# A change to a kernel

A Trainium2 kernel in raw Bass. Each change is traced through the code before it is run; then its result is given, and at the end why.

## The inputs

From the reference program:

~~~python
D_MODEL = 1024
BATCH = 1
SEQ = 256
DEPTH = 2
PLE_DIM = 256
SC_WIDTH = 512
SC_CONV = 3
GLA_HEADS = 4
GLA_DK = 64
GLA_DV = 128
GLA_GATE_RANK = 16
GLA_TAU = 16.0
GLA_CHUNK = 64
MLA_HEADS = 4
MLA_NOPE = 128
MLA_ROPE = 64
MLA_V = 128
MLA_Q_RANK = 256
MLA_KV_RANK = 128
ROPE_THETA = 10000.0
Q_BLOCK = 128
N_GROUPS = 8
EXPERTS_PER_GROUP = 8
N_EXPERTS = N_GROUPS * EXPERTS_PER_GROUP
TOP_K = 2
EXPERT_HIDDEN = 256
MOE_BLOCK = 128
DN_ALPHA = (2 * DEPTH) ** 0.25
DN_BETA = (8 * DEPTH) ** -0.25
LN_EPS = 1e-5
RMS_EPS = 1e-6
GLA_QK = GLA_HEADS * GLA_DK
GLA_VW = GLA_HEADS * GLA_DV
MLA_QK = MLA_NOPE + MLA_ROPE
MLA_VW = MLA_HEADS * MLA_V
IN_SPLIT_SIZES = (SC_WIDTH, SC_WIDTH, SC_WIDTH,
                  GLA_QK, GLA_QK, GLA_VW, GLA_GATE_RANK, GLA_VW,
                  MLA_Q_RANK, MLA_KV_RANK, MLA_ROPE,
                  D_MODEL, D_MODEL, D_MODEL)
BR_WIDTH = SC_WIDTH + GLA_VW + MLA_VW
kernel_name = "hybrid_conv_gla_mla_hmoe_deepnorm"
~~~

The reference program's inputs, by name, type and shape:

~~~text
x: float32 [1, 256, 1024]
p: float32 [2, 1, 256, 256]
positions: int32 [1, 256]
ln0_g: float32 [1024]
ln0_b: float32 [1024]
w_in: float32 [2, 1024, 6608]
w_conv: float32 [2, 3, 512]
w_gla_gate: float32 [2, 16, 256]
b_gla_gate: float32 [2, 256]
gla_norm_g: float32 [2, 128]
mla_q_norm_g: float32 [2, 256]
mla_kv_norm_g: float32 [2, 128]
w_uq: float32 [2, 256, 768]
w_ukv: float32 [2, 128, 1024]
w_br: float32 [2, 1536, 1024]
w_o: float32 [2, 1024, 1024]
ln1_g: float32 [2, 1024]
ln1_b: float32 [2, 1024]
w_grp: float32 [2, 1024, 8]
b_grp: float32 [2, 8]
w_exp: float32 [2, 1024, 8, 8]
b_exp: float32 [2, 8, 8]
w_gate: float32 [2, 64, 1024, 256]
w_up: float32 [2, 64, 1024, 256]
w_down: float32 [2, 64, 256, 1024]
ln2_g: float32 [2, 1024]
ln2_b: float32 [2, 1024]
w_ple_gate: float32 [2, 1024, 1024]
b_ple_gate: float32 [2, 1024]
w_ple_up: float32 [2, 256, 1024]
ln3_g: float32 [2, 1024]
ln3_b: float32 [2, 1024]
~~~

## The kernel

This version passes the check below. Parts that the changes do not touch are left out, as marked.

~~~python
from contextlib import ExitStack
import numpy as np
import concourse.bass as bass
from concourse import mybir
F32 = mybir.dt.float32
I32 = mybir.dt.int32
U32 = mybir.dt.uint32
ALU = mybir.AluOpType
ACT = mybir.ActivationFunctionType
AX = mybir.AxisListType
D, SEQ, DEPTH, PLE = 1024, 256, 2, 256
T, K = SEQ // 128, D // 128
SC, GH, DK, DV, LR, CH = 512, 4, 64, 128, 16, 64
TAU = 16.0
MH, NOPE, ROPE, MV, QR, KVR = 4, 128, 64, 128, 256, 128
NG, EPG, NE, HID = 8, 8, 64, 256
# ... lines 17 to 19 left out
NLG = NG + NE
# ... lines 21 to 28 left out
RING = 12
SLOT = 2048
GROUPS = NE // 4
OVER = 16
ALLG = GROUPS + OVER // 4
ROUND = 2
JOBS = ["xT0_lo", "xT0_hi", "xT1_lo", "xT1_hi", "lat", "grP", "gqk", "vecT", "glr", "z", "latT", "krT", "gvQ",
        "gvR", "qn", "qr", "kn", "vv", "ktT", "ab", "qrT", "AT", "sc0", "kv0", "kv2", "sc1", "cxP", "cxQ", "pT0", "pT1",
        "glao", "uT", "yc", "none", "none"]
DVE_STEPS = ["xs_rv_ready", "first_r", "ws_rv_ready", "vg_ready", "rs_ready", "xs_cx_ready", "ws_cx_ready", "t2_cx_ready",
             "t4_cx_ready", "u_ready", "x1_half"]
BRANCHES = ("a", "c", "b")
BROW = {"a": 0, "b": 1, "c": 2}
for _b in BRANCHES:
    JOBS += [f"gate_{_b}P", f"gate_{_b}Q", f"br_{_b}0", f"br_{_b}1"]
    if _b == "a":
        JOBS += ["ybT"]
JOBS += ["mT0_lo", "mT0_hi", "mT1_lo", "mT1_hi", "wo00", "wo01", "wo10", "wo11", "x1T0_lo", "x1T0_hi", "none", "none", "logit0", "x1T1_lo", "x1T1_hi", "none",
         "none", "rank", "none", "none", "none", "none", "acc0", "acc1"]
JOBS += ["pu0", "pTr", "x2T0_hi", "pu1", "pg00", "x2T0_lo", "x2T1_hi", "pg10", "none", "x2T1_lo", "pg11", "none",
         "none", "pg01", "none", "none"]
assert len(JOBS) % 4 == 0
JOBS_OF = [len([j for j in JOBS[p::4] if j != "none"]) for p in range(4)]
UNITS = ["lat0", "lat1", "gr0", "gr1", "gqk0", "gqk1", "gv0", "gv1", "uq", "ukv", "ab0", "ab1", "ac0", "ac1",
         "ax0", "ax1"]
for _b in BRANCHES:
    UNITS += [f"gate_{_b}00", f"gate_{_b}10", f"gate_{_b}11", f"gate_{_b}01", f"wbr_{_b}0", f"wbr_{_b}1"]
UNITS += ["wo_00", "wo_01", "wo_10", "wo_11", "ln1"]
MOE0 = len(UNITS)
MOE_UNITS = ALLG * 12
TAIL = ["p", "pup", "pgw00", "pgw01", "pgw10", "pgw11", "bple", "ln2", "ln3"]
TAIL0 = MOE0 + MOE_UNITS
# ... lines 61 to 66 stand in the diff
    order, last, landings, over_landings, layers = list(range(RING)), {}, {}, {}, []
    last[order[-1]], landings[order[-1]] = 0, 1
    for L in range(DEPTH):
        r = [order[(MOE0 + i) % RING] for i in range(RING)]
        gate = [[EARLY + 5, r[0], r[1], r[2]], [EARLY + 1, EARLY + 2, SIG, MERGED]]
        up = [[r[3], r[4], EARLY, EARLY + 3], r[7:11]]
        down = [[EARLY + 4, r[5], r[6], LATE], [r[11], XSLOT, r[6], LATE]]
        slots = [order[q % RING] for q in range(MOE0)]
        for s in range(ALLG):
            slots += gate[s % 2] + up[s % 2] + down[s % 2]
        slots += [r[0], r[1], r[2], r[3], r[4], r[5], r[7], r[8], r[9]]
        prev, land, over = [], [], []
        for i in range(RING, SLOTS):
            last[i] = None
        for q, slot in enumerate(slots):
            prev.append(last.get(slot))
            last[slot] = 1 + L * PER_LAYER + q
            table = over_landings if MOE0 + 12 * MID <= q < MOE0 + 12 * (MID + OVERG) else landings
            table[slot] = table.get(slot, 0) + 1
            land.append(landings.get(slot, 0))
            over.append(over_landings.get(slot, 0))
        carried = order[-1]
        order = [r[10], r[11], r[6], r[0], r[1], r[2], r[3], r[4], r[5], r[7], r[8], r[9]]
        layers.append(dict(slots=slots, prev=prev, land=land, over=over, carried=carried))
    return layers
PLAN = plan()
SMALL_LOADS = 17
IDLE = {"first LayerNorm": 3, "first x": 1, "first xT": 1, "router": 0, "second LayerNorm": 6}
ROUND_LINKS, OVER_LINKS, TABLE_LINKS = 0, 0, 15
PAIRS = (MID - 2) // 2
def build(nc, a):
    ctx = ExitStack()
    with ctx:
        def sb(name, shape, dt=F32):
            return ctx.enter_context(nc.sbuf_tensor(name, shape, dt))
        def sem(name):
            return ctx.enter_context(nc.semaphore(name))
        ring = sb("ring", [128, RING, SLOT])
        x = sb("x", [128, T, D])
        xT = sb("xT", [128, K, SEQ])
        ident = sb("ident", [128, 128])
        gmask = sb("gmask", [128, 128], I32)
        smask = sb("smask", [128, 128])
        tri = sb("tri", [128, 128])
        ones = sb("ones", [128, 128])
        iota = sb("iota", [128, NE])
        iota32m = sb("iota32m", [128, 7])
# ... lines 114 to 151 left out
        merged = v2(oM, T, D)
# ... lines 153 to 222 left out
        NR = 4 * (ALLG + 1)
# ... lines 224 to 226 left out
        nov = v2(area(NE), NE)
        cum = v2(area(NE), NE)
        ov = v2(area(4 * OVER), 4, OVER)
        cnt = v2(area(NE), NE)
# ... lines 231 to 235 left out
        hT = pads[:, 1536:1792].rearrange("p (c n) -> p c n", c=2)
# ... lines 237 to 249 left out
        ps = ctx.enter_context(nc.psum_tensor("ps", [128, 8, 512], F32))
        full = [sem(f"job_full{p}") for p in range(4)]
        free = [sem(f"job_free{p}") for p in range(4)]
        landed = [sem(f"landed{i}") for i in range(SLOTS)]
        over_landed = [sem(f"over_landed{i}") for i in range(SLOTS)]
        ring_free = sem("ring_free")
# ... lines 256 to 263 left out
        consts, ident_ready = sem("consts"), sem("ident_ready")
        dve_chain, act_chain = sem("dve_chain"), sem("act_chain")
        pool_chain = sem("pool_chain")
        ev = {n: sem(n) for n in (
            "lat_squares lat_normed kr_ready zabs_ready lnz_ready "
            "bcum_ready exps_ready gla_in_ready ktF_ready qr_ready "
            "ya_ready max0_ready exp0_ready "
            "soft0_ready max1_ready exp1_ready soft1_ready o_squares "
            "xp0_ready xp_ready xp_high_ready gmax_ready gexp_ready dtop_ready etop_ready asg0_ready asg_ready over_ready table_ready "
            "alpha_ready acc_begun router_sums_ready "
            "first_rv silu_ready_rs cs_ready ang_ready").split()}
        dve_steps = sem("dve_steps")
        for n in DVE_STEPS:
            ev[n] = dve_steps
        ws_ready, xs_ready = sem("weight_sums"), sem("x_sums")
        rv_full, rv_read = sem("rv_products"), sem("rv_products_read")
        cx_full, cx_read = sem("cx_products"), sem("cx_products_read")
        product_full, product_read = sem("product_full"), sem("product_read")
        branch_full, branch_read = sem("branch_products"), sem("branch_products_read")
        branch_ws, ys_ready = sem("branch_weight_sums"), sem("y_sums")
        sig_ready = sem("sig_ready")
        gate_summed, merged_ready = sem("gate_summed"), sem("merged_ready")
        sig_used, pgs_sig = sem("sig_used"), sem("ple_sigmoid")
        P_ready, gathered, xg_a, xg_d = sem("P_ready"), sem("gathered"), sem("xg_by_act"), sem("xg_by_dve")
        pwt_full, pwt_ready = sem("pwt_full"), sem("pwt_ready")
# ... lines 289 to 295 stand in the diff
        power_in, power_out = sem("power_in"), sem("power_out")
        eps_added, mixed = sem("eps_added"), sem("mixed")
        first_rank, second_logits, first_P = sem("first_rank"), sem("second_logits"), sem("first_P")
        gathered_low = sem("gathered_low")
        weights_ready = sem("weights_ready")
        def bank(p, i=0):
            return 2 * (p % 4) + i
        def job(name):
            n = JOBS.index(name)
            return n % 4, len([j for j in JOBS[n % 4:n:4] if j != "none"])
        def pair(name):
            p = job(name)[0]
            return ps[:, 2 * p:2 * p + 2, :].rearrange("p a b -> p (a b)")
        def half(name, i):
            return ps[:, 2 * job(name)[0] + i, :]
        def wait_full(eng, name, L):
            p, i = job(name)
            eng.wait_ge(full[p], L * JOBS_OF[p] + (i + 1))
        def wait_free(eng, name, L):
            p, i = job(name)
            eng.wait_ge(free[p], L * JOBS_OF[p] + (i + 1))
        def wait_read(eng, name, L):
            p, i = job(name)
            eng.wait_ge(free[p], L * JOBS_OF[p] + (i + 2))
        def unit_pos(name):
            return UNITS.index(name) if name in UNITS else TAIL0 + TAIL.index(name)
        def slot_ap(i):
            if i < RING:
                return ring[:, i, :]
            if i == XSLOT:
                return x.rearrange("p t d -> p (t d)")
            o = slot0 + SLOT * (i - RING)
            return S[:, o:o + SLOT]
        def unit(name, L):
            return slot_ap(PLAN[L]["slots"][unit_pos(name)])
        def wait_unit(eng, name, L):
            q = unit_pos(name)
            eng.wait_ge(landed[PLAN[L]["slots"][q]], 16 * PLAN[L]["land"][q])
        def wait_ln3(eng, L):
            if L:
                wait_unit(eng, "ln3", L - 1)
            else:
                eng.wait_ge(landed[PLAN[0]["carried"]], 16)
# ... lines 339 to 354 left out
        def power(L, what, t=0):
# ... lines 356 to 359 left out
        def _(sp):
            def issue(q, L, src, dst):
                wait_slot(q, L)
                sp.dma_start(dst, src).then_inc(landed[PLAN[L]["slots"][q]], 16)
            def wait_slot(q, L):
                slot, prev = PLAN[L]["slots"][q], PLAN[L]["prev"][q]
                if prev is not None:
                    sp.wait_ge(ring_free, prev + 1)
                elif slot == XSLOT:
                    once(sp, "xp_high_ready", L)
                    once(sp, "acc_begun", L)
                elif slot == SIG:
                    sp.wait_ge(sig_used, 6 * L + 6)
                elif slot == MERGED:
                    wait_full(sp, "mT1_hi", L)
                elif slot in (EARLY + 1, EARLY + 2):
                    sp.wait_ge(sig_used, 6 * L + 6)
                elif slot == EARLY + 5:
                    wait_full(sp, "ybT", L)
                elif slot >= RING:
                    reader = unit_pos("wbr_b1" if slot == LATE else f"gate_{BRANCHES[-1]}01")
                    sp.wait_ge(ring_free, 1 + L * PER_LAYER + reader + 1)
            def w_rows(w, L, r0, nk, c0, nc_):
                return w[L:L + 1, r0:r0 + 128 * nk, c0:c0 + nc_].rearrange("l (k p) n -> p (l k) n", p=128)
            def rows_unit(q, L, w, r0, nk, c0, nc_):
                dst = slot_ap(PLAN[L]["slots"][q])[:, 0:nk * nc_].rearrange("p (k n) -> p k n", k=nk)
                issue(q, L, w_rows(w, L, r0, nk, c0, nc_), dst)
            def small_loads(L):
# ... lines 388 to 402 left out
                sp.dma_start(br[:, NG:NLG], a["b_exp"][L:L + 1, :].to_broadcast([128, NE])).then_inc(small, 16)
# ... lines 404 to 408 left out
            for L in range(DEPTH):
                for q, name in enumerate(UNITS):
                    if q == 4:
                        if L == 0:
                            sp.dma_start(slot_ap(PLAN[0]["carried"]), a["ln0"].rearrange("g d -> (g d)").unsqueeze(0)
                                         .to_broadcast([128, 2 * D])).then_inc(landed[PLAN[0]["carried"]], 16)
# ... lines 415 to 423 left out
                    elif name.startswith("gate_"):
                        c0 = C_GATE + D * BROW[name[5]] + 512 * int(name[6])
# ... lines 426 to 430 left out
                    elif name == "ln1":
                        issue(q, L, a["ln1"][L:L + 1, :, :].rearrange("l g d -> l (g d)")
                              .to_broadcast([128, 2 * D]), slot_ap(PLAN[L]["slots"][q]))
                def load(q, n, experts, arrived, step=None, skipped=0):
                    slot, w = PLAN[L]["slots"][q + n], (a["w_gate"], a["w_up"], a["w_down"])[n // 4]
                    if skipped:
                        sp.wait_ge(ring_free, PLAN[L]["prev"][q + n] + 1 - skipped)
                    elif step is None:
                        wait_slot(q + n, L)
                    else:
                        sp.wait_ge(ring_free, step + (PLAN[L]["prev"][q + n] + 1))
                    alone(sp)
                    src = w[bass.ds(experts[n % 4], 1), :, :]
                    src = src.rearrange("e (p k) n -> p (e k n)", k=K) if n < 8 else \
                        src.rearrange("e (p c) n -> p (e c n)", c=2)
                    sp.dma_start(slot_ap(slot), src).then_inc(arrived[slot], 16)
                def load_part(m, part, g=None, skipped=0):
                    s = m if m < MID else m + OVERG
                    if g is None:
                        experts = [L * NE + 4 * m + j for j in range(4)]
                    else:
                        experts = [g * 8 + (L * NE + 4 * m + j) for j in range(4)]
                    for n in part:
                        load(MOE0 + 12 * s, n, experts, landed, None if g is None else g * 24, skipped)
                GATE, UP, GATE_UP, DOWN_LO, DOWN_HI = range(4), range(4, 8), range(8), range(8, 10), range(10, 12)
                def load_pairs(m):
                    with sp.Fori(0, PAIRS) as g:
                        for uu in range(2):
                            load_part(m + uu, GATE_UP, g)
                            load_part(m + uu - 1, DOWN_HI, g)
                            load_part(m + uu, DOWN_LO, g)
                load_part(0, range(12))
                load_part(1, GATE_UP)
                load_part(1, DOWN_LO)
                load_pairs(2)
                once(sp, "over_ready", L)
                alone(sp)
                n_over = sp.value_load(oe[0:1, OVER:OVER + 1], min_val=0, max_val=OVER)
                with sp.If(n_over > 0):
                    load_part(MID - 1, DOWN_HI)
                    once(sp, "table_ready", L)
                    alone(sp)
                    with sp.Fori(0, OVERG // 2) as g:
                        for uu in range(2):
                            es = [sp.value_load(oe[0:1, bass.ds(g * 8 + (4 * uu + j), 1)], min_val=0, max_val=NE - 1)
                                  for j in range(4)]
                            for n in range(12):
                                load(MOE0 + 12 * (MID + uu), n, [e + L * NE for e in es], over_landed, g * 24)
                    load_part(MID, GATE_UP)
                with sp.Else():
                    load_part(MID, GATE_UP, None, 12 * OVERG)
                    load_part(MID - 1, DOWN_HI)
                    sp.sem_inc(ring_free, 12 * OVERG)
                    for q in range(MOE0 + 12 * MID, MOE0 + 12 * (MID + OVERG)):
                        sp.sem_inc(over_landed[PLAN[L]["slots"][q]], 16)
                load_part(MID, DOWN_LO)
                load_pairs(MID + 1)
# ... lines 488 to 495 stand in the diff
                        issue(q, L, a[name][L:L + 1, :, :].rearrange("l g d -> l (g d)")
                              .to_broadcast([128, 2 * D]), slot_ap(PLAN[L]["slots"][q]))
                    elif name == "p":
                        rows_unit(q, L, a["p"], 0, T, 0, PLE)
                    elif name == "pup":
                        rows_unit(q, L, a["w_ple_up"], 0, 2, 0, D)
                    elif name.startswith("pgw"):
                        rows_unit(q, L, a["w_ple_gate"], 512 * int(name[4]), 4, 512 * int(name[3]), 512)
                    elif name == "bple":
                        issue(q, L, a["b_ple_gate"][L:L + 1, :].to_broadcast([128, D]),
                              slot_ap(PLAN[L]["slots"][q])[:, 0:D])
            for t in range(T):
                for n in range(2):
                    sp.wait_ge(out_half, 2 * t + n + 1)
                    sp.dma_start(a["out"][0, 128 * t:128 * t + 128, 512 * n:512 * n + 512],
                                 x[:, t, 512 * n:512 * n + 512]).then_inc(out_done, 16)
            sp.wait_ge(out_done, 16 * 2 * T)
        @block.gpsimd
        def _(pool):
            for sm in (*free, x_ready):
                pool.sem_inc(sm, 1)
            n = 1
            def c(ins):
                nonlocal n
                n += 1
# ... lines 521 to 551 left out
            pool.iota(iota[:, :], [[1, NE]], base=0, channel_multiplier=0, allow_small_or_imprecise_dtypes=True)
# ... lines 553 to 569 left out
        def _(pe):
            mm = pe.matmul
# ... lines 572 to 575 left out
            def fm(name, units, L, nk=K, rhs=None, release=True):
# ... lines 577 to 582 left out
                for m in range(4):
                    for k in range(nk):
                        ins = mm(out[:, m * SEQ:m * SEQ + SEQ], w[k // per][:, k % per, m * 128:m * 128 + 128],
# ... lines 586 to 591 left out
            def tm_tile(name, units, L, ncols, t):
# ... lines 593 to 597 left out
                for k in range(K):
                    ins = mm(half(name, t)[:, 0:ncols], xT[:, k, 128 * t:128 * t + 128], w[k // 4][:, k % 4, :],
# ... lines 600 to 611 left out
            def flush(ins):
                if pending[0]:
                    ins.then_inc(ring_free, pending[0])
                    pending[0] = 0
            def product(out, lhsT, rhs, more=False, signal=None):
                last = lhsT.shape[1] - 1
                for k in range(last + 1):
                    ins = mm(out, lhsT[:, k, :], rhs[:, k, :], start=(k == 0 and not more), stop=(k == last),
                             skip_group_check=True)
# ... lines 621 to 629 left out
            def keep_clock(out, n):
                for _ in range(n):
                    mm(out, ident[:, :], ident[:, :].unsqueeze(1).to_broadcast([128, out.shape[1], 128]), start=True, stop=True)
# ... lines 633 to 648 left out
            def tm_quarter(name, unit_names, lhsT, L, t, n, between=None):
                start_job(name, L)
                for k in range(K):
# ... lines 652 to 655 left out
                    ins = mm(half(name, 0), lhsT[:, k, 128 * t:128 * t + 128], w[:, k % 4, :],
# ... lines 657 to 663 left out
            keep_clock(ps[:, 7, :].rearrange("p (a n) -> p a n", a=4), IDLE["first LayerNorm"])
            pe.wait_ge(pre_vec, 16)
            pe.transpose(ps[:, 6, 0:16], ln0rows, ident[0:16, 0:16]).then_inc(ln0_full, 1)
            keep_clock(ps[:, 7, :].rearrange("p (a n) -> p a n", a=4), IDLE["first x"])
            transposes_of_x("xT", 0, 0, 0)
            pe.wait_ge(lnT_ready, 1)
            keep_clock(ps[:, 7, :].rearrange("p (a n) -> p a n", a=4), IDLE["first xT"])
            for L in range(DEPTH):
# ... lines 672 to 693 left out
                for k in range(K):
                    j, n = k % 4, (LR if k == K - 1 else 32)
                    ins = mm(pair("glr")[32 * j:32 * j + n, 0:SEQ], wl[:, LR * k:LR * k + n], xT[:, k, :],
# ... lines 697 to 702 left out
                for i in range(2):
                    ins = mm(pair("z")[:, i * SEQ:i * SEQ + SEQ], wgg[:, i * 128:i * 128 + 128], glrT,
# ... lines 705 to 739 left out
                for h in range(MH):
                    for k in range(2):
                        ins = mm(pair("qn")[:, h * SEQ:h * SEQ + SEQ], wuq[:, k, h, 0:NOPE], cqT[:, k, :],
# ... lines 743 to 748 left out
                for t in range(T):
                    for k in range(2):
                        ins = mm(half("qr", t)[:, 0:MH * ROPE], cqT[:, k, 128 * t:128 * t + 128],
# ... lines 752 to 756 left out
                for h in range(MH):
                    ins = mm(pair("kn")[:, h * SEQ:h * SEQ + SEQ], wukv[:, h, 0:NOPE], ckvT, start=True, stop=True)
                end_job("kn", ins)
                start_job("vv", L)
                for t in range(T):
                    ins = mm(half("vv", t), ckvT[:, 128 * t:128 * t + 128], wukv[:, :, NOPE:NOPE + MV],
# ... lines 763 to 774 left out
                end_job("ktT", mm(half("ktT", 1)[:, 0:2 * NLG], ones[:, :], router_sums, start=True, stop=True))
# ... lines 776 to 788 left out
                for t in range(T):
                    for h in range(GH):
                        o = (t * GH + h) * 128
                        ins = mm(pair("AT")[:, o:o + 128], ke[:, h // 2, 128 * t:128 * t + 128],
                                 qpad[:, h, 128 * t:128 * t + 128], start=True, stop=True)
                end_job("AT", ins)
                def scores(name, t, nkeys):
                    start_job(name, L)
                    for h in range(MH):
                        o = h * nkeys
                        mm(pair(name)[:, o:o + nkeys], qnT[:, h, 128 * t:128 * t + 128], knT[:, h, 0:nkeys],
                           start=True, stop=False)
                        ins = mm(pair(name)[:, o:o + nkeys], qrT[:, h // 2, 128 * t:128 * t + 128],
# ... lines 802 to 808 left out
                def increments(name, chunks):
                    start_job(name, L)
                    for c in chunks:
                        p0, t = 64 * (c % 2), c // 2
                        for i in range(2):
                            ins = mm(half(name, c % 2)[:, i * 256:i * 256 + 256], kt[p0:p0 + 64, t, i, :],
# ... lines 815 to 857 left out
                for t in range(T):
                    for h in range(GH):
                        o = half("glao", t)[:, h * 128:h * 128 + 128]
                        ins = mm(o, ATm[:, t, h, :], vg[:, t, h * 128:h * 128 + 128], start=True, stop=True,
                                 skip_group_check=True)
                        for cc in range(2):
                            c = 2 * t + cc
                            if c:
                                ins = mm(o[64 * cc:64 * cc + 64, :], qpad[:, h, 64 * c:64 * c + 64],
                                         St[:, c - 1, h // 2, (h % 2) * 128:(h % 2) * 128 + 128],
                                         start=False, stop=True, skip_group_check=True)
# ... lines 869 to 880 left out
                for h in range(MH):
                    o = h * SEQ
                    ins = mm(pair("yc")[:, o:o + SEQ], vm[:, 0, h * 128:h * 128 + 128], pT0[:, h, :],
                             start=True, stop=True, skip_group_check=True)
                    if h == 0:
                        flush(ins)
                    ins = mm(pair("yc")[:, o + 128:o + 256], vm[:, 1, h * 128:h * 128 + 128], pT1[:, h, :],
                             start=False, stop=True, skip_group_check=True)
# ... lines 889 to 1001 left out
                def logits(t, n):
# ... lines 1003 to 1006 left out
                    for k in range(4 * n, 4 * n + 4):
                        ins = mm(out[:, 0:NLG], x1T[t][:, k, :], wr[:, k, :], start=(k == 0), stop=(k == K - 1))
# ... lines 1009 to 1014 left out
                def rank_of_first_tile():
# ... lines 1016 to 1018 left out
                    mm(r[:, 0:NE], tri[:, :], asg[:, 0, :], start=True, stop=True, skip_group_check=True)
                    mm(r[:, NE:3 * NE], ones[:, :], asg[:, 0, :].unsqueeze(1).to_broadcast([128, 2, NE]),
                       start=False, stop=False, skip_group_check=True).then_inc(first_rank, 1)
# ... lines 1022 to 1030 left out
                def begin_acc(t):
# ... lines 1032 to 1034 left out
                    for n in range(2):
                        if t == 1:
                            if n == 0:
                                once(pe, "x1_half", L)
                            else:
                                pe.wait_ge(xfinal, xT_turn(L, 1, t))
                                pe.sem_inc(ring_free, pending[0])
                                pending[0] = 0
                        ins = mm(half(f"acc{t}", n), alpha_ident, x[:, t, 512 * n:512 * n + 512],
                                 start=True, stop=True, skip_group_check=True)
# ... lines 1045 to 1052 left out
                def gather_of_first_tile():
# ... lines 1054 to 1056 left out
                    for k in range(K):
                        mm(ps[:, k // 4, (k % 4) * 128:(k % 4) * 128 + 128], xT[:, k, 0:128], Psel[0][:, 0, :],
                           start=(k % 4 == 0), stop=False, skip_group_check=True)
                def gather_of_second_tile(c):
                    pe.wait_ge(P_ready, c)
                    once(pe, "xp_ready", L)
                    for k in range(K):
                        if k == 4:
                            once(pe, "xp_high_ready", L)
                        ins = mm(ps[:, k // 4, (k % 4) * 128:(k % 4) * 128 + 128], xT[:, k, 128:256], Psel[0][:, 1, :],
                                 start=False, stop=True, skip_group_check=True)
# ... lines 1068 to 1071 left out
                keep_clock(ps[:, 7, :].rearrange("p (a n) -> p a n", a=4), IDLE["router"])
                once(pe, "asg_ready", L)
                r = half("rank", 0)
                mm(r[:, NE:2 * NE], tri[:, :], asg[:, 1, :], start=False, stop=True, skip_group_check=True)
                end_job("rank", mm(r[:, 2 * NE:3 * NE], ones[:, :], asg[:, 1, :], start=False, stop=True,
                                   skip_group_check=True))
                pe_release(1)
                begin_acc(1).then_inc(ev["acc_begun"], 1)
                def slot_of(s, n, arrived, count, step):
                    q = MOE0 + 12 * s + n
                    turn = 16 * PLAN[L][count][q]
                    slot = PLAN[L]["slots"][q]
                    pe.wait_ge(arrived[slot], turn if isinstance(step, int) else step * (16 if n < 10 else 32) + turn)
                    return slot_ap(slot)
                def gather(c, pb):
                    pe.wait_ge(P_ready, c)
                    for k in range(K):
                        for t in range(T):
                            ins = mm(ps[:, k // 4, (k % 4) * 128:(k % 4) * 128 + 128], xT[:, k, 128 * t:128 * t + 128],
# ... lines 1091 to 1097 left out
                def gate_up(s, arrived, count, step=0, first=False, between=None, taken=None):
                    for i in range(2):
                        w = [slot_of(s, 4 * i + j, arrived, count, step).rearrange("p (k n) -> p k n", k=K)
                             for j in range(4)]
                        for k in range(K):
                            if taken is not None and i == 0 and k % 4 == 0:
                                pe.wait_ge(xg_a if k == 0 else xg_d, taken)
                            for j in range(4):
                                ins = mm(ps[32 * j:32 * j + 32, 2, i * 256:i * 256 + 256],
                                         xgT[:, k, 32 * j:32 * j + 32], w[j][:, k, :],
                                         start=(k == 0), stop=(k == K - 1))
                                if i == 0 and k == 0 and j == 0 and not first:
                                    ins.then_inc(ring_free, 1)
                                if i == 1 and k == K - 1 and j == 2:
                                    ins.then_inc(ring_free, 3)
                        if i == 0:
                            ins.then_inc(ring_free, 4)
                            if between is not None:
                                between()
                    ins.then_inc(h_full, 1)
                def hidden_transposes(c):
                    pe.wait_ge(h_ready, c)
                    for cc in range(2):
                        ins = pe.transpose(ps[:, 3, 128 * cc:128 * cc + 128], hperm[:, cc, :], ident[:, :])
                        if cc == 0:
                            ins.then_inc(ring_free, 1)
                    ins.then_inc(ht_full, 1)
                def weight_transposes(c, pb):
                    pe.wait_ge(ht_ready, c)
                    pe.wait_ge(weights_ready, c)
# ... lines 1128 to 1143 stand in the diff
                    for t in range(T):
                        for n in range(2):
                            if t == 0 and n == 1:
                                if ends:
                                    p_transposes()
                                pe.wait_ge(y_high, c)
                            ins = mm(half(f"acc{t}", n), PwT[:, 128 * t:128 * t + 128],
                                     ysb[:, n * 512:n * 512 + 512], start=False, stop=True, skip_group_check=True)
                            if alone_behind and t == 0 and n == 0:
                                ins.then_inc(ring_free, 1)
                        if t == 0 and ends:
                            end_job("acc0", ins)
                    if ends:
                        end_job("acc1", ins)
                    else:
                        ins.then_inc(combined, 1)
                def p_transposes():
                    start_job("pTr", L)
                    wait_unit(pe, "p", L)
                    pin = unit("p", L)[:, 0:T * PLE].rearrange("p (t n) -> p t n", t=T)
                    for i in range(2):
                        for t in range(T):
                            o = i * SEQ + t * 128
                            ins = pe.transpose(pair("pTr")[:, o:o + 128], pin[:, t, i * 128:i * 128 + 128], ident[:, :])
                    end_job("pTr", ins)
                def section(s0, ends):
                    c0 = L * ALLG + s0
                    first = s0 == 0
                    def turn(uu, c, step, last=False):
                        gather(c + 2, (uu + 1) % 2)
                        hidden_transposes(c + 1)
                        gather_taken(c + 2)
                        weight_transposes(c + 1, uu % 2)
                        down(s0 + uu, landed, "land", step)
                        if last:
                            def between():
                                combine(c + 1)
                            gate_up(s0 + uu + 1, landed, "land", step, between=between)
                        else:
                            gate_up(s0 + uu + 1, landed, "land", step)
                            combine(c + 1)
                    if first:
                        gather_of_second_tile(c0 + 1)
                        wait_read(pe, "rank", L)
                    else:
                        gather(c0 + 1, 0)
                    gate_up(s0, landed, "land", first=True, taken=c0 + 1)
                    with pe.Fori(0, PAIRS) as g:
                        for uu in range(2):
                            turn(uu, g * 2 + (c0 + uu), g)
# ... lines 1194 to 1200 stand in the diff
                alone(pe)
                n_over = pe.value_load(oe[0:1, OVER:OVER + 1], min_val=0, max_val=OVER)
                with pe.If(n_over > 0):
                    with pe.Fori(0, OVERG // 2) as g:
                        for uu in range(2):
                            c = g * 2 + (L * ALLG + MID + uu + 1)
                            gather(c, 0)
                            gather_taken(c)
                            gate_up(MID + uu, over_landed, "over", g, first=True)
                            hidden_transposes(c)
                            weight_transposes(c, 0)
                            down(MID + uu, over_landed, "over", g)
                            combine(c, True)
                with pe.Else():
                    pe.drain()
                    for sm in (gathered_low, gathered, pwt_full, h_full, ht_full, y_low, y_full, combined):
                        pe.sem_inc(sm, OVERG)
                section(MID + OVERG, True)
                def ple_up(n, t):
                    if t == 0:
                        start_job(f"pu{n}", L)
                    w = unit("pup", L).rearrange("p (k n) -> p k n", k=2)
                    for k in range(2):
                        ins = mm(half(f"pu{n}", t), pT[:, k, 128 * t:128 * t + 128],
                                 w[:, k, n * 512:n * 512 + 512], start=(k == 0), stop=(k == 1))
# ... lines 1226 to 1248 left out
        def _(act):
# ... lines 1250 to 1253 left out
            def copy_out(name, L, dst, src):
                wait_full(act, name, L)
                done(name, act.copy(dst, src))
# ... lines 1257 to 1277 left out
            for L in range(DEPTH):
# ... lines 1279 to 1379 left out
                def take_gather(c):
                    act.wait_ge(gathered_low, c)
                    act.copy(xgT[:, 0:4, :].rearrange("p k n -> p (k n)"), ps[:, 0, :]).then_inc(xg_a, 1)
                def take_silu(c):
                    act.wait_ge(h_full, c)
                    act.activation(silu, ps[:, 2, 0:256], ACT.Silu).then_inc(silu_ready, 1)
                def take_hidden(c):
                    act.wait_ge(ht_full, c)
                    act.copy(hT.rearrange("p c n -> p (c n)"), ps[:, 3, 0:256]).then_inc(ht_ready, 1)
                def take_down(c):
                    act.wait_ge(y_low, c)
                    act.copy(ysb[:, 0:512], ps[:, 0, :]).then_inc(y_ready, 1)
                def section(s0):
                    c0 = L * ALLG + s0
                    take_gather(c0 + 1)
                    with act.Fori(0, MID - 1) as g:
# ... lines 1396 to 1399 left out
                    take_silu(c0 + MID)
                    take_hidden(c0 + MID)
                    take_down(c0 + MID)
# ... lines 1403 to 1406 left out
                with act.If(n_over > 0):
                    with act.Fori(0, OVERG) as g:
                        c = g + (L * ALLG + MID + 1)
# ... lines 1410 to 1417 left out
                section(MID + OVERG)
# ... lines 1419 to 1436 left out
        def _(dve):
# ... lines 1438 to 1445 left out
            def ln_stats(src, t, h):
                link(dve.bn_stats(st6[:, t, h, :], src[:, t, 512 * h:512 * h + 512]))
            def moments(t):
                dve.bn_aggr(mv[:, t, :], st6[:, t, :, :]).then_inc(power_in, 1)
            def normalise_x(src, L, what, t):
                dve.wait_ge(power_out, power(L, what, t))
                dve.tensor_scalar(x[:, t, :], src[:, t, :], mv[:, t, 0:1], rstd[:, t:t + 1],
# ... lines 1453 to 1458 left out
            def rows(slot):
                return slot_ap(slot).rearrange("p (g d) -> p g d", g=2)
            def rows_of(name, L):
                return unit(name, L).rearrange("p (g d) -> p g d", g=2)
            def rows_ln3(L):
                return rows_of("ln3", L - 1) if L else rows(PLAN[0]["carried"])
# ... lines 1465 to 1479 left out
            dve.tensor_copy(lnT[:, :], ps[:, 6, 0:16]).then_inc(lnT_ready, 1)
# ... lines 1481 to 1502 left out
            for L in range(DEPTH):
# ... lines 1504 to 1616 left out
                qv = ps[:, bank(job("qr")[0]):bank(job("qr")[0]) + 2, 0:MH * ROPE].rearrange("p t (h n) -> p t h n", h=MH)
# ... lines 1618 to 1637 left out
                ins = dve.scalar_tensor_tensor(wr, sums[:, NLG:2 * NLG].unsqueeze(1).to_broadcast([128, K, NLG]),
                                               -1.0 / D, wr, ALU.mult, ALU.add)
# ... lines 1640 to 1659 left out
                def mask_and_max(t, name, sct, n):
                    wait_full(dve, name, L)
                    src = pair(name)[:, 0:MH * n].rearrange("p (h n) -> p h n", h=MH)
                    if t == 1:
                        dve.tensor_copy(sct[:, :, 0:128], src[:, :, 0:128])
                    ins = dve.tensor_tensor(sct[:, :, n - 128:n], src[:, :, n - 128:n],
# ... lines 1666 to 1812 left out
                def branch_out(n, b):
# ... lines 1814 to 1816 left out
                    def arrived(i):
# ... lines 1818 to 1831 left out
                    arrived(1)
# ... lines 1833 to 1838 left out
                    arrived(2)
# ... lines 1840 to 1842 left out
                    arrived(3)
# ... lines 1844 to 1850 left out
                    arrived(4)
# ... lines 1852 to 1858 left out
                    arrived(5)
# ... lines 1860 to 1929 left out
                def scale_and_bias(t):
                    dve.wait_ge(x_ready, xT_turn(L, 1, t) + 1)
                    dve.wait_ge(power_out, power(L, "ln1", t))
                    for c in ((slice(0, D),) if t == 0 else (slice(0, 512), slice(512, D))):
                        ins = dve.scalar_tensor_tensor(x[:, t, c], x[:, t, c], rstd[:, t:t + 1],
                                                       rows_of("ln1", L)[:, 1, c], ALU.mult, ALU.add)
                        if c.stop < D:
# ... lines 1937 to 1977 left out
                def rank(t):
# ... lines 1979 to 1982 left out
                    link(dve.scalar_tensor_tensor(rankx[:, t, 0:NE], half("rank", 0)[:, t * NE:t * NE + NE], 1.0,
                                                  asg[:, t, :], ALU.add, ALU.mult))
                    link(dve.tensor_scalar(rankx[:, t, 0:NE], rankx[:, t, 0:NE], 1.0, None, ALU.subtract))
# ... lines 1986 to 2008 left out
                done("rank", dve.tensor_copy(cnt, half("rank", 0)[:, 2 * NE:3 * NE]))
                dve.memset(rankx[:, :, NE + OVER:NR], -1.0)
                dve.memset(wx[:, :, NE + OVER:NR], 0.0)
                wait_read(dve, "rank", L)
                dve.wait_ge(P_ready, L * ALLG + 1)
# ... lines 2014 to 2029 left out
                for t in range(T):
                    dve.tensor_scalar(wx[:, t, 0:NE], iota[:, :], rt[:, t, 25:26], rt[:, t, 23:24], ALU.is_equal, ALU.mult)
# ... lines 2032 to 2034 left out
                link(dve.tensor_tensor(wx[:, :, 0:NE], wx[:, :, 0:NE], PwT[:, 0:128].rearrange("p (t e) -> p t e", t=2), ALU.add))
                weigh_P(slice(0, 4), 0)
                def table():
                    i16 = iota[:, 0:OVER].unsqueeze(2).to_broadcast([128, OVER, NE])
                    def over_e(ap):
                        return ap.unsqueeze(1).to_broadcast([128, OVER, NE])
                    link(dve.tensor_tensor_scan(cum, ones[:, 0:NE], nov, 0.0, ALU.mult, ALU.add))
# ... lines 2042 to 2047 left out
                    signal("table_ready", dve.tensor_scalar(oe[:, 0:OVER], ov[:, 0, :], float(NE - 1), None, ALU.min))
                    link(dve.tensor_tensor(big[0], over_e(iota[:, :]),
                                           ov[:, 0, :].unsqueeze(2).to_broadcast([128, OVER, NE]), ALU.is_equal))
                    for t in range(T):
                        link(dve.tensor_tensor(big[1], big[0], over_e(rankx[:, t, 0:NE]), ALU.mult))
                        link(dve.tensor_reduce(rankx[:, t, NE:NE + OVER], big[1], AX.X, ALU.add))
                        dve.tensor_tensor(rankx[:, t, NE:NE + OVER], rankx[:, t, NE:NE + OVER], ov[:, 2, :],
                                          ALU.subtract)
                        link(dve.tensor_tensor(big[1], big[0], over_e(wx[:, t, 0:NE]), ALU.mult))
                        link(dve.tensor_reduce(wx[:, t, NE:NE + OVER], big[1], AX.X, ALU.add))
                def take_gather(c):
                    dve.wait_ge(gathered, c)
                    dve.tensor_copy(xgT[:, 4:8, :].rearrange("p k n -> p (k n)"), ps[:, 1, :]).then_inc(xg_d, 1)
                def take_hidden(c):
                    dve.wait_ge(silu_ready, c)
                    dve.tensor_tensor(hperm.rearrange("p c q -> p q c"), silu.rearrange("p (q c) -> p q c", c=2),
                                      ps[:, 2, 256:512].rearrange("p (q c) -> p q c", c=2), ALU.mult).then_inc(h_ready, 1)
                def take_PwT(c):
                    dve.wait_ge(pwt_full, c)
                    dve.tensor_copy(PwT, ps[:, 3, 256:512]).then_inc(pwt_ready, 1)
                def take_down(c):
                    dve.wait_ge(y_full, c)
                    dve.tensor_copy(ysb[:, 512:1024], ps[:, 1, :]).then_inc(y_high, 1)
# ... lines 2071 to 2076 left out
                def section(s0, m0):
                    c0 = L * ALLG + s0
# ... lines 2079 to 2097 left out
                    take_hidden(c0 + MID - 1)
                    take_gather(c0 + MID)
                    take_PwT(c0 + MID - 1)
                    take_down(c0 + MID - 1)
                    take_hidden(c0 + MID)
                    take_PwT(c0 + MID)
                    take_down(c0 + MID)
# ... lines 2105 to 2107 left out
                with dve.If(n_over > 0):
                    ch.base, ch.c = start, 0
                    dve.wait_ge(combined, L * (ALLG - 1) + MID)
                    table()
                    alone(dve)
                    assert ch.c == TABLE_LINKS
                    with dve.Fori(0, OVERG) as g:
                        ch.base, ch.c = g * OVER_LINKS + (start + TABLE_LINKS), 0
                        c = g + (L * ALLG + MID + 1)
                        build_P(bass.ds(g * 4 + NE, 4), 0, c)
                        weigh_P(bass.ds(g * 4 + NE, 4), 0)
# ... lines 2119 to 2130 left out
                build_P(slice(4 * MID, 4 * MID + 4), 0, L * ALLG + MID + OVERG + 1)
                weigh_P(slice(4 * MID, 4 * MID + 4), 0)
                section(MID + OVERG, MID)
# ... lines 2134 to 2205 left out
def kernel(**inputs):
# ... lines 2207 to 2209 left out
    lay = {
# ... lines 2211 to 2213 left out
        "w_exp": arr["w_exp"].reshape(DEPTH, D, NE), "b_exp": arr["b_exp"].reshape(DEPTH, NE),
        "w_gate": arr["w_gate"].reshape(DEPTH * NE, D, HID), "w_up": arr["w_up"].reshape(DEPTH * NE, D, HID),
        "w_down": arr["w_down"].reshape(DEPTH * NE, HID, D),
# ... lines 2217 to 2225 left out
    aps["out"] = nc.dram_tensor("out", (1, SEQ, D), F32, kind="ExternalOutput").ap()
# ... lines 2227 to 2229 left out
~~~

## The check

Each version is built for the chip and then run in the instruction-level simulator with its race detector on. The run must end, and the outputs must be finite and agree with the reference within bounds. A version can fail by a data race, a semaphore race, a deadlock, NaN or inf, wrong values, a read of memory that it has not written, or a refusal by the build. The simulator fills memory that was never written with NaN and refuses most reads of bytes that still belong to an earlier tile. The race detector takes semaphore waits and drains, with what follows from them, as order. Queue order serves between TensorE's matmuls and transposes, except in the row-tile case below; on another engine it does not order a compute instruction's write after an earlier compute instruction's read, whatever the distance. It also counts as data races, when nothing orders them, two engines on one PSUM bank and 32-partition quadrant, reads included; two matmuls from different row tiles of one tiling mode into one bank and quadrant; and two Pool instructions in which different Q7 cores both read or both write the same 16 partitions, the cores being counted from each operand's start partition. A wait on an engine's compute instruction covers its earlier compute instructions. Most reads of SBUF or PSUM bytes last written under another tensor's name are refused, padding included.

## Change 1, to the kernel above

~~~diff
--- before.py
+++ after.py
@@ -61,6 +61,7 @@
 PER_LAYER = TAIL0 + len(TAIL)
 OVERG = OVER // 4
 MID = GROUPS // 2
+LAST_DOWN = range(MOE0 + 12 * (ALLG - 1) + 8, MOE0 + 12 * ALLG)
 SIG, MERGED, EARLY, LATE, XSLOT = RING + 1, RING, RING + 2, RING + 8, RING + 9
 SLOTS = RING + 10
 def plan():
@@ -289,7 +290,7 @@
         h_full, silu_ready, h_ready = sem("h_full"), sem("silu_ready"), sem("h_ready")
         ht_full, ht_ready = sem("ht_full"), sem("ht_ready")
         y_low, y_full, y_ready, y_high = sem("y_low_full"), sem("y_full"), sem("y_ready"), sem("y_high")
-        combined = sem("combined")
+        combined, last_parts = sem("combined"), sem("last_down_parts")
         out_done = sem("out_done")
         last_half, out_half = sem("last_half"), sem("out_half")
         passed = sem("waits_passed")
@@ -488,8 +489,14 @@
                 load_part(GROUPS - 1, GATE)
                 load_part(GROUPS - 2, DOWN_HI)
                 load_part(GROUPS - 1, UP)
-                load_part(GROUPS - 1, DOWN_LO)
-                load_part(GROUPS - 1, DOWN_HI)
+                for c in range(2):
+                    for n in range(4):
+                        if c == 0:
+                            wait_slot(LAST_DOWN[n], L)
+                        slot, e = PLAN[L]["slots"][LAST_DOWN[n]], L * NE + 4 * (GROUPS - 1) + n
+                        src = a["w_down"][e:e + 1, :, :].rearrange("e (p c) n -> p c (e n)", c=2)
+                        sp.dma_start(slot_ap(slot)[:, D * c:D * c + D], src[:, c, :]).then_inc(
+                            last_parts if c else landed[slot], 16)
                 for i, name in enumerate(TAIL):
                     q = TAIL0 + i
                     if name in ("ln2", "ln3"):
@@ -1128,16 +1135,29 @@
                     for t in range(T):
                         ins = pe.transpose(ps[:, 3, 256 + 128 * t:384 + 128 * t], Pw[pb][:, t, :], ident[:, :])
                     ins.then_inc(pwt_full, 1)
-                def down(s, arrived, count, step=0):
-                    w = [slot_of(s, 8 + j, arrived, count, step).rearrange("p (c n) -> p c n", c=2) for j in range(4)]
-                    for n in range(2):
-                        for cc in range(2):
-                            for j in range(4):
-                                ins = mm(ps[32 * j:32 * j + 32, n, :], hT[:, cc, 32 * j:32 * j + 32],
-                                         w[j][:, cc, n * 512:n * 512 + 512], start=(cc == 0), stop=(cc == 1))
-                                if n == 1 and cc == 1 and j == 2:
-                                    ins.then_inc(ring_free, 3)
-                        ins.then_inc((y_low, y_full)[n], 1)
+                def down(s, arrived, count, step=0, parted=False):
+                    if parted:
+                        slots = [PLAN[L]["slots"][q] for q in LAST_DOWN]
+                        w = [slot_ap(slot).rearrange("p (c n) -> p c n", c=2) for slot in slots]
+                        order = [(n, cc) for cc in range(2) for n in range(2)]
+                    else:
+                        w = [slot_of(s, 8 + j, arrived, count, step).rearrange("p (c n) -> p c n", c=2) for j in range(4)]
+                        order = [(n, cc) for n in range(2) for cc in range(2)]
+                    for n, cc in order:
+                        if parted and n == 0:
+                            if cc == 0:
+                                for slot, q in zip(slots, LAST_DOWN):
+                                    pe.wait_ge(landed[slot], 16 * PLAN[L]["land"][q])
+                            else:
+                                pe.wait_ge(last_parts, 64 * (L + 1))
+                        for j in range(4):
+                            ins = mm(ps[32 * j:32 * j + 32, n, :], hT[:, cc, 32 * j:32 * j + 32],
+                                     w[j][:, cc, n * 512:n * 512 + 512], start=(cc == 0), stop=(cc == 1),
+                                     skip_group_check=parted)
+                            if n == 1 and cc == 1 and j == 2:
+                                ins.then_inc(ring_free, 3)
+                        if cc == 1:
+                            ins.then_inc((y_low, y_full)[n], 1)
                 def combine(c, alone_behind=False, ends=False):
                     pe.wait_ge(y_ready, c)
                     pe.wait_ge(pwt_ready, c)
@@ -1194,7 +1214,7 @@
                     turn(MID - 2, c0 + MID - 2, 0, ends)
                     hidden_transposes(c0 + MID)
                     weight_transposes(c0 + MID, 1)
-                    down(s0 + MID - 1, landed, "land")
+                    down(s0 + MID - 1, landed, "land", parted=ends)
                     combine(c0 + MID, True, ends)
                 section(0, False)
                 once(pe, "over_ready", L)
~~~

### Trace

1. The hunks, in order.
 - `LAST_DOWN`: a module range of four load positions in a layer.
 - A new semaphore `last_parts`, beside `combined`.
 - SP: the last group's four `w_down` loads become eight half loads. First halves increment `landed[slot]`, second halves `last_parts`.
 - `down` gains `parted`: a new loop order over `(n, cc)`, its own waits, and `skip_group_check`. It touches PSUM banks 0 and 1, `ring_free`, `y_low` and `y_full`.
 - `section` passes `parted=ends` for its last `down`.

2. Positions. `GROUPS` = 16, `OVER` = 16, `ALLG` = 20, `OVERG` = 4, `MID` = 8. `LAST_DOWN` runs from MOE0+236 to MOE0+239. The removed `load_part(15, ...)` had s = 15 + 4 = 19 and n = 8..11, so q = MOE0 + 228 + 8..11, the same four. On the PE side `section(MID + OVERG, True)` has s0 = 12, so its last `down` is s = 19. `section(0, False)` passes `parted=False` for s = 7, and the over loop passes nothing. Both sides name the same slots.

3. Slots and waits before the writes. s = 19 is odd, so `down[1]` gives `r[11], XSLOT, r[6], LATE`. For n = 0 and 1 the previous user is s = 17; for n = 2 and 3 it is s = 18, since both parities share those two. All four `prev` values are numbers, so `wait_slot` takes `sp.wait_ge(ring_free, prev + 1)`. It runs only for c = 0. Is a c = 1 half then written unguarded? All four waits precede, in SP's program, the first c = 1 `dma_start`, and each wait covers the release of its whole slot, so both halves are free. The old `load` also called `alone(sp)`, whose body is left out; `issue` starts a DMA straight after `wait_slot` without it, and nothing here comes from a register.

4. Can these SP waits block for ever? For n = 3 the release of `LATE` by s = 18 is needed. `down(18)` frees three with `ins.then_inc(ring_free, 3)`, and the fourth comes from the first matmul of `gate_up(19)`, where `not first` holds. That matmul needs the gate weights of s = 19. They are issued earlier by `load_part(GROUPS - 1, GATE)`, while `down(18)` needs `load_part(GROUPS - 2, DOWN_HI)`, also earlier. Nothing PE must do first depends on the eight new DMAs, so SP advances.

5. Bytes and shapes. e = L*64 + 60 + n reaches 127 for L = 1, inside 128 experts. The old view was `p (e c n)`, so column c*1024 + n holds row 2p + c. The new view `p c (e n)` indexed by c is [128, 1024], placed at `D * c:D * c + D`. The layout is the same. e has size 1, so grouping it with n is a plain run. Eight destinations are disjoint, each 4 KiB per partition, with 128 partitions outermost. `XSLOT` is `x` seen as [128, 2048], the view already used for s = 17.

6. Semaphores. `landed[slot]` still rises by 16 once per position, because only c = 0 uses it, so `16 * PLAN[L]["land"][q]` stays right for this and later loads. It now vouches for only the first half. The second halves give `last_parts` 4*16 = 64 per layer, and PE waits for 64, then 128. The Trainium skill's DMA page warns that two DMAs sharing one semaphore can satisfy a partial wait early. Here the wait is for the full sum of every DMA issued, so no strict subset meets it. Could layer 1 increments leak into the layer 0 wait? The layer 1 DMAs are issued after SP sees `ring_free` counts that PE produces in layer 1, after PE has passed the wait for 64. That closes it.

7. PE reads. `order` is (0,0), (1,0), (0,1), (1,1). At (0,0) PE waits on four `landed` values; (1,0) reads the same c = 0 halves. At (0,1), n == 0 and cc == 1 wait for `last_parts`; (1,1) follows on the same queue. `w[j][:, 0, ...]` covers columns 0..1023 and `w[j][:, 1, ...]` 1024..2047, matching the DMA halves exactly. No second-half byte is read before the 64.

8. PSUM accumulation. The suspicion: two open groups, with one start clearing the other. (0,0) with `start=True` writes bank 0, quadrants 0 to 3, one per j; (1,0) does so in bank 1. The page on PSUM says a starting matmul clears bits over its own 2 KiB bank and the quadrants it writes. Bank 1's starts therefore leave bank 0's bits set, and (0,1) adds. Each j has its own quadrant, so j = 1 does not clear j = 0. Each sum still adds cc = 0 then cc = 1, giving the same values. `skip_group_check` is already used by other matmuls here. lhsT has K = 128 for all, so these are column tiles and no row tiles differ.

9. PSUM against the other engines. Bank 1 is now written before bank 0 is finished. Who last read bank 1? DVE, in `take_down` for s = 18, signalling `y_high`. PE waits `y_high` inside `combine(c + 1)`, which the last turn runs as `between` in `gate_up(19)`, before this `down`. The same `combine` waits `y_ready` for ACT's read of bank 0. No gather follows. During the new `down`, `y_low` is incremented on j = 3 of (0,1), the last write to bank 0; ACT then copies bank 0 while PE writes bank 1. `y_full` comes on j = 3 of (1,1). Each rises once, as consumers expect.

10. Releases. `ring_free` gets 3 on j = 2 of (1,1). Matmuls complete in program order, so every read of slots 0 to 2 is done by then. Slot 3 is released by `combine(c0 + MID, True, ends)` at its first matmul, behind j = 3. j = 2 and j = 3 are different instructions, so no instruction carries two increments. The total stays at 4.

11. Reuse after the layer. `TAIL` takes r[0..5] and r[7..9], not these slots. Next-layer loads into r[11] and r[6] wait for the releases of step 10, which follow the `last_parts` wait, so they are ordered behind the second-half DMAs. `x` gets its next values from `acc0` and `acc1`, whose `end_job` stands behind the same matmuls; the DVE lines that write `x` there are left out.

12. Names and the non-parted path. `slots` is set and used only when `parted`. With `parted` false, order (0,0), (0,1), (1,0), (1,1) reproduces the old nest, and the increment at cc == 1 falls on the old instruction. SP's new loop variables stand at the builder level of `sp`; `load` and `issue` take their own arguments.

13. Weighing. No fault was met. The riskiest access is the read of the second halves at cc = 1, since `landed` no longer covers them; `pe.wait_ge(last_parts, 64 * (L + 1))` closes it. Interleaved accumulation is closed by the separate banks. What remains uncertain lies in left-out helpers such as `alone`. The forecast is that the version passes.

Verdict before the run: it passes the check (chance of passing: 91 in 100).

### Result

The version passed the check. It also gave the right result on a Trainium2 chip.

## Why change 1 passed

A near version failed with a semaphore race:

~~~text
SemaphoreRace: PE (I-4316) waits for semaphore $110 landed2 >= 192, which can be met by SP (I-1033) (incremented it to 192) and also by SP (I-1040) (incremented it to 208): on hardware the wait may pass after either.
~~~

From that version to this one:

~~~diff
--- before.py
+++ after.py
@@ -84,5 +84,5 @@
             last[slot] = 1 + L * PER_LAYER + q
             table = over_landings if MOE0 + 12 * MID <= q < MOE0 + 12 * (MID + OVERG) else landings
-            table[slot] = table.get(slot, 0) + (2 if q in LAST_DOWN else 1)
+            table[slot] = table.get(slot, 0) + 1
             land.append(landings.get(slot, 0))
             over.append(over_landings.get(slot, 0))
@@ -291,5 +291,5 @@
         ht_full, ht_ready = sem("ht_full"), sem("ht_ready")
         y_low, y_full, y_ready, y_high = sem("y_low_full"), sem("y_full"), sem("y_ready"), sem("y_high")
-        combined = sem("combined")
+        combined, last_parts = sem("combined"), sem("last_down_parts")
         out_done = sem("out_done")
         last_half, out_half = sem("last_half"), sem("out_half")
@@ -496,5 +496,6 @@
                         slot, e = PLAN[L]["slots"][LAST_DOWN[n]], L * NE + 4 * (GROUPS - 1) + n
                         src = a["w_down"][e:e + 1, :, :].rearrange("e (p c) n -> p c (e n)", c=2)
-                        sp.dma_start(slot_ap(slot)[:, D * c:D * c + D], src[:, c, :]).then_inc(landed[slot], 16)
+                        sp.dma_start(slot_ap(slot)[:, D * c:D * c + D], src[:, c, :]).then_inc(
+                            last_parts if c else landed[slot], 16)
                 for i, name in enumerate(TAIL):
                     q = TAIL0 + i
@@ -1145,6 +1146,9 @@
                     for n, cc in order:
                         if parted and n == 0:
-                            for slot, q in zip(slots, LAST_DOWN):
-                                pe.wait_ge(landed[slot], 16 * (PLAN[L]["land"][q] - 1 + cc))
+                            if cc == 0:
+                                for slot, q in zip(slots, LAST_DOWN):
+                                    pe.wait_ge(landed[slot], 16 * PLAN[L]["land"][q])
+                            else:
+                                pe.wait_ge(last_parts, 64 * (L + 1))
                         for j in range(4):
                             ins = mm(ps[32 * j:32 * j + 32, n, :], hT[:, cc, 32 * j:32 * j + 32],
~~~

The weak point is how PE learns that each half of the last `w_down` slots has landed. SP issues the second half of a slot without waiting for PE to pass its wait for the first: `wait_slot` runs only for `c == 0`, and those waits ask only for releases that PE makes before this `down`.

The near version put both increments on `landed[slot]`, and PE waited for `16 * (PLAN[L]["land"][q] - 1 + cc)`. Slot 2 in layer 0 is `r[11]`: four loads among `UNITS` and eight from odd groups make the first half its 12th increment, 192, and the second half 208. The message names these values: the wait for 192 can be met by I-1033 or I-1040, which by this count are the two halves of that slot. The DMA page says the harm: a DMA's 16 is made up of separate completions by up to 16 engines, so a second DMA in flight on the same semaphore can fill the count before the first has landed.

Here `last_parts if c else landed[slot]` gives the second halves their own semaphore, and `table.get(slot, 0) + 1` counts one landing per slot. The next increment of such a slot's `landed` needs a `ring_free` release made after PE's wait. `pe.wait_ge(last_parts, 64 * (L + 1))` asks for the whole sum of the four DMAs of each layer, so no subset meets it. Banks 0 and 1 keep the interleaved sums apart.

The trace in hindsight. The forecast was right. Step 6 decided it: only `c == 0` increments `landed[slot]`, and 4 × 16 = 64 per layer is the full sum on `last_parts`, so 64 and 128 cannot be met early. Step 7 tied each half to its wait. Steps 8 and 9 closed the bank questions, with `y_ready` and `y_high` taken in the earlier `combine`.

Steps 3 and 13 note that `alone` is left out, and step 11 that DVE lines are; the pass settles, for the simulator, that dropping `alone(sp)` before these loads does no harm.

To carry over. When one load is split into two DMAs issued back to back and the consumer waits for each part, check that the first part's wait cannot be met by the second part's increments: a separate semaphore per part, or one wait for the full sum.
